# A change to a kernel

A Trainium2 kernel in raw Bass. Each change is traced through the code before it is run; then its result is given, and at the end why.

## The inputs

From the reference program:

~~~python
D_MODEL = 1024
BATCH = 1
SEQ = 512
DEPTH = 2
D_FF = 4 * D_MODEL
NORM_EPS = 1e-6
N_EVEN = (DEPTH + 1) // 2
N_ODD = DEPTH // 2
GDN_HEADS = 8
GDN_HEAD_DIM = 64
GDN_WIDTH = GDN_HEADS * GDN_HEAD_DIM
GDN_CONV = 4
GDN_CHUNK = 64
SC_WIDTH = D_MODEL - GDN_WIDTH
SC_CONV = 3
EVEN_IN = 4 * GDN_WIDTH + 2 * GDN_HEADS + 3 * SC_WIDTH
NSA_HEADS = 16
NSA_HEAD_DIM = D_MODEL // NSA_HEADS
NSA_KV_GROUPS = 4
NSA_HPG = NSA_HEADS // NSA_KV_GROUPS
NSA_KV_WIDTH = NSA_KV_GROUPS * NSA_HEAD_DIM
CMP_BLOCK = 32
CMP_STRIDE = 16
CMP_HIDDEN = 256
SEL_BLOCK = 64
N_SELECT = 16
WINDOW = 512
Q_BLOCK = 128
ODD_IN = NSA_HEADS * NSA_HEAD_DIM + 6 * NSA_KV_WIDTH + 3 * NSA_HEADS
ROPE_THETA = 500000.0
ROPE_DIM = NSA_HEAD_DIM // 4
N_HEADS = D_MODEL // 128
QK_NOPE_DIM = 64
QK_ROPE_DIM = 32
QK_HEAD_DIM = QK_NOPE_DIM + QK_ROPE_DIM
V_HEAD_DIM = 64
ATTN_WIDTH = N_HEADS * V_HEAD_DIM
Q_LORA_RANK = D_MODEL // 4
KV_LORA_RANK = D_MODEL // 4
ROPE_THETA_2 = 10000.0
N_BRANCHES = 2
def setup_inputs(seed=0):
    out = dict(first_inputs(seed))
    for name, value in second_inputs(seed + 1).items():
        if name != "x":
            out[name + "_2"] = value
    return out
def setup_inputs(seed=0):
    import zlib
    import numpy as np
    out = dict(_drawn_inputs(seed))
    spreads = {}
    factors = {'mix_norm': 4.146,
     'mlp_norm': 5.125,
     'final_norm': 5.281,
     'ev_o_norm': 8.0,
     'od_cmp_pos': 3.553,
     'norm_g_2': 4.035,
     'q_latent_g_2': 8.0,
     'kv_latent_g_2': 8.0,
     'w_uq_2': 3.502,
     'q_head_g_2': 8.0,
     'k_head_g_2': 8.0,
     'b_merge_2': 7.545}
    for name, (base, spread) in spreads.items():
        noise = np.random.default_rng([zlib.crc32(name.encode()), seed]).standard_normal(out[name].shape)
        drawn = base * np.exp(spread * noise) if base else spread * noise
        out[name] = jnp.asarray(drawn.astype(out[name].dtype))
    for name, factor in factors.items():
        out[name] = (out[name] * factor).astype(out[name].dtype)
    return out
~~~

## The kernel

This version passes the check below. Parts that the changes do not touch are left out, as marked.

~~~python
import numpy as np
from concourse import mybir
F32 = mybir.dt.float32
F32R = mybir.dt.float32r
BF16 = mybir.dt.bfloat16
ACT = mybir.ActivationFunctionType
ALU = mybir.AluOpType
AX = mybir.AxisListType.X
P = 128
T = 512
D = 1024
KT = D // P
NT = T // P
FF_PARTS = 8
RING = 3
# ... lines 16 to 41 left out
def columns(widths):
    at, out = 0, {}
    for name, width in widths:
        out[name] = (at, width)
        at += width
# ... lines 47 to 59 left out
AB_ROWS = 40
def rope_rows(theta, rot, base, width):
# ... lines 62 to 66 left out
    for r0 in range(base, P, width):
# ... lines 68 to 97 left out
def stream_of(inp):
# ... lines 99 to 126 left out
    ab = np.zeros((D, AB_ROWS), w.dtype)
    ab[:, 0:GDN_H], ab[:, 32:32 + GDN_H] = w[:, 2048:2056], w[:, 2056:2064]
    blocks.append(pad(np.concatenate([ab[k:k + P] for k in range(0, D, P)], 1), TILES * P))
# ... lines 130 to 162 left out
    for l in range(LAYERS2):
        w = inp["w_in_2"][l]
        cq, ckv, kpe, za, uf, zf, ga, gf = np.split(w, np.cumsum([256, 256, 32, 512, 512, 512, 1024]), axis=1)
# ... lines 166 to 282 left out
def plan_core():
    block, bank, split, beside, early = {}, {}, {}, {}, set()
# ... lines 285 to 296 left out
    def gemm(keys, blocks, pool=0, apart=False):
        nonlocal at
        if apart:
            early.update(keys[:-1])
        for key in keys:
            block[key] = (at, at + blocks - 1)
            use(key, pool)
        at += blocks
    def scratch(*key):
        use(key, 1)
    def splits(*keys):
        for key in keys:
            split[key] = len(split)
# ... lines 310 to 315 left out
    def each(name, *rest, n):
        for m in range(n):
            gemm([(name, *rest, m)], 1)
# ... lines 319 to 381 left out
    gemm([("ab",)], 1)
    for t, tile in enumerate(GDN_TILES):
        gemm([tile], 1)
# ... lines 385 to 393 left out
    for m in range(0, KT, 2):
        gemm([("outb", m), ("outb", m + 1)], 1, apart=True)
# ... lines 396 to 406 left out
    for m in range(0, KT, 2):
        gemm([("out", 0, m), ("out", 0, m + 1)], 1, apart=True)
# ... lines 409 to 413 left out
    gemm([("gl_gates",)], 1)
# ... lines 415 to 417 left out
    for key, half in NSA_FRONT:
# ... lines 419 to 421 left out
        else:
            gemm([key], 1)
    scratch("rcol")
    scratch("gateT")
    gemm([("ks", 1)], 1)
# ... lines 427 to 429 left out
    gemm([("v", tt) for tt in range(NT)], 4)
# ... lines 431 to 445 left out
    for l in range(LAYERS2):
# ... lines 447 to 449 left out
        gemm([("kpe", l, 0)], 1, pool=1)
        each("uf", l, n=4)
        for which in (1, 0):
            scratch("lat", l, which)
        splits(*[("cn", l, i) for i in LATENTS])
        gemm([("kn", l, i) for i in range(4)], 1, apart=True)
        gemm([("uq", l, n) for n in range(4)], 1, apart=True)
        gemm([("uq", l, n) for n in range(4, 6)], 1, apart=True)
        turn[0] += 2
        gemm([("v2", l, tt) for tt in range(NT)], 1, apart=True)
# ... lines 460 to 485 left out
    return block, bank, split, beside, early, at, sums
class Core:
    pass
def place(nc, c):
# ... lines 490 to 507 left out
    c.w_hi, at = put("w_hi", [P, RING, TILES * P], at, F32R)
    c.w_lo, at = put("w_lo", [P, RING, TILES * P], at, F32R)
# ... lines 510 to 532 left out
    c.h_hi, _ = put("h_hi", [P, KT, T], h, F32R)
    c.h_lo, _ = put("h_lo", [P, KT, T], h + 16384, F32R)
# ... lines 535 to 618 left out
    c.q_hi, _ = put("q_hi", [P, 4, T], a + 16384, F32R)
    odd = [put(f"u_odd_{i}", [P, 2, T // 2], o + 2048 * i)[0] for i in range(2)]
    o += 4096
    c.head_t, _ = put("head_t", [P, 2, T], a + 16384)
    far, o = put("prob2_far", [P, 2, T], o)
    near = [put(f"prob2_{i}", [P, 2, T], at_rstd + 4096 * i)[0] for i in range(2)]
    c.prob2 = [*near, far]
    c.u_odd = [odd[g // 2][:, g % 2, :] for g in range(FG)]
    c.k_pe_hi, o = put("k_pe_hi", [P, T], o, F32R)
    c.probT2, _ = put("probT2", [P, 2, 2, T], a + 8192)
    c.kpe, _ = put("kpe", [P, T], a + 8192 + 4096)
    c.k_root, _ = put("k_root", [P, 4, T], a)
    c.kn = [far[:, 0, :], far[:, 1, :], c.probT2[:, 0, 0, :], c.probT2[:, 0, 1, :]]
    assert o <= tail, o - tail
    place_gates(c, put, local, at_rstd, a)
    c.u_f, _ = put("u_f", [P, 4, T], a + 16384 + 8192)
def place_gates(c, put, local, at_rstd, a):
    far = local + 57344
    c.t2_hi, _ = put("t2_hi", [P, PAIRS, 4, HALF], local, F32R)
    low, o = put("t2_lo", [P, 3, 4, HALF], local + 40960, F32R)
    low_far, _ = put("t2_lo_far", [P, 1, 4, HALF], far, F32R)
    c.t2_lo = [low[:, i] for i in range(3)] + [low_far[:, 0]]
    c.w_hi_g, o = put("w_hi_g", [P, 2, 4 * SUM_BLOCK], local + 16384 + 512 - 4 * PAIR_SHIFT, F32R)
    c.w_lo_g, o = put("w_lo_g", [P, 2, 4 * SUM_BLOCK], o, F32R)
    o = (o + 63) // 64 * 64
    c.part_g, o = put("part_g", [P, 3, HALF], o)
    c.first_g, o = put("first_g", [P, 2, HALF], o)
    last, o = put("gated_last", [P, T], o)
    assert o <= local + 40960
    at = [at_rstd, at_rstd + 2048, local + 53248, local + 55296, at_rstd + 4096, at_rstd + 6144, far + 4096]
    c.gated = [put(f"gated_{m}", [P, T], offset)[0][:, :] for m, offset in enumerate(at)] + [last[:, :]]
    pairs = [(at[0], at[1]), (at[2], at[3]), (local, local + 4096), (local + 2048, local + 6144)]
    c.m_hi, c.m_lo = [[t[:, k, :] for k in range(4)] + [put(f"{name}_{k}", [P, T], offsets[part], F32R)[0][:, :]
                                                       for k, offsets in enumerate(pairs, 4)]
                      for part, (name, t) in enumerate((("m_hi", c.a_hi), ("m_lo", c.a_lo)))]
def sum_slots(c, i):
    return (c.w_hi_s, c.w_lo_s) if i < UP_SUMS else (c.w_hi_g, c.w_lo_g)
def add_semaphores(nc, ctx, c):
    def sem(name):
        return ctx.enter_context(nc.semaphore(name))
    c.raw_loaded = [sem(f"raw_loaded_{i}") for i in range(RING)]
    c.bank_filled = [sem(f"bank_filled_{i}") for i in range(8)]
    c.bank_read = [sem(f"bank_read_{i}") for i in range(8)]
    c.x_loaded = [sem(f"x_loaded_{i}") for i in range(4)]
    c.common_loaded = sem("common_loaded")
    c.params_loaded = sem("params_loaded")
    c.params_rest = sem("params_rest")
    c.phase0_loaded = sem("phase0_loaded")
    c.phase1_loaded = sem("phase1_loaded")
    c.phase2_loaded = sem("phase2_loaded")
    c.out_written = sem("out_written")
    c.w_hi_ready = sem("w_hi_ready")
    c.w_lo_ready = sem("w_lo_ready")
    c.block_used = sem("block_used")
    c.w21_ready = sem("w21_ready")
    c.weight_sums = sem("weight_sums")
    c.s_hi_ready = sem("s_hi_ready")
    c.s_lo_ready = sem("s_lo_ready")
    c.gained = sem("gained")
    c.t_ready = sem("t_ready")
    c.first_ready = sem("first_ready")
    c.relu_ready = sem("relu_ready")
    c.split_src = sem("split_src")
    c.merged = sem("merged")
    c.split_hi = sem("split_hi")
    c.split_lo = sem("split_lo")
    c.vector_step = sem("vector_step")
    c.scalar_step = sem("scalar_step")
    c.sq_ready = sem("sq_ready")
    c.sq_used = sem("sq_used")
    c.sq_lo_ready = sem("sq_lo_ready")
    c.masks_rounded = sem("masks_rounded")
    c.total_ready = sem("total_ready")
    c.total_hi_ready = sem("total_hi_ready")
    c.norm_sq = sem("norm_sq")
    c.norm_sum = sem("norm_sum")
    c.norm_ready = sem("norm_ready")
    c.rstd_ready = sem("rstd_ready")
    c.final_ready = sem("final_ready")
    c.gain_ready = sem("gain_ready")
    c.conv_ready = sem("conv_ready")
    c.silu_done = sem("silu_done")
    c.gate_ready = sem("gate_ready")
    c.sig_ready = sem("sig_ready")
    c.g_e_ready = sem("g_e_ready")
    c.g_ln_ready = sem("g_ln_ready")
    c.g_ready = sem("g_ready")
    c.egt_ready = sem("egt_ready")
# ... lines 707 to 763 left out
def program_tensor(pe, nc, c, block, bank, split, beside, early, sum_blocks):
    mm = nc.tensor.matmul
    ident, ones = c.common[:, 0:P], c.ones_r[:, :].bitcast(F32)
    sums = [0]
    def claim(key):
        b, n, _ = bank[key]
        if n:
            pe.wait_ge(c.bank_read[b], n)
        return c.psum[b]
# ... lines 773 to 784 left out
    def three(out, w_hi, w_lo, x_hi, x_lo, first, last, shared=False):
        mm(out, w_hi, x_lo, start=first, stop=False, skip_group_check=shared)
        mm(out, w_lo, x_hi, start=False, stop=False, skip_group_check=shared)
        return mm(out, w_hi, x_hi, start=False, stop=last, skip_group_check=shared)
    def gemm(key, x_hi, x_lo, tile0=0, needs=None, cols=T, view=None, beside=None, width=P):
        out = claim(key)[0:width, 0:cols]
        if view:
            out = view(out)
        for k in range(len(x_hi)):
            b, t = block[key][0] + (tile0 + k) // TILES, (tile0 + k) % TILES
            if k == 0 or t == 0:
                pe.wait_ge(c.w_lo_ready, b + 1)
            if needs:
                needs(k)
            w = slice(t * width, t * width + width)
            ins = three(out, c.w_hi[:, b % RING, w], c.w_lo[:, b % RING, w], x_hi[k], x_lo[k],
                        k == 0, k == len(x_hi) - 1)
            if t == TILES - 1:
                ins.then_inc(c.block_used, 1)
            elif key in early and k == len(x_hi) - 1:
                ins.then_inc(fill(key), 1)
            if beside:
                beside(k)
    def token_major(keys, x_hi, x_lo, n_in, needs=None, beside=None):
        outs = [claim(key) for key in keys]
        first, last = block[keys[0]]
        for k in range(n_in):
            b, half = first + k // 2, k % 2
            if half == 0:
                pe.wait_ge(c.w_lo_ready, b + 1)
            if needs:
                needs(k)
            w = slice(half * T, half * T + T)
            for tt in range(NT):
                t = slice(tt * P, tt * P + P)
                ins = three(outs[tt][:, :], x_hi[:, k, t], x_lo[:, k, t], c.w_hi[:, b % RING, w], c.w_lo[:, b % RING, w],
                            k == 0, k == n_in - 1)
            if half:
                ins.then_inc(c.block_used, 1)
# ... lines 824 to 826 left out
    def sum_rounded(key, over, n=1):
        out = claim(key)
# ... lines 829 to 835 left out
    def sum_squares(key, over, n=1, rows=P):
        out = claim(key)
# ... lines 838 to 842 left out
    def norm_sum(n):
        i = NORMS.index(n)
        out = claim(("ssq", n))
# ... lines 846 to 853 left out
    def parted(*key, first=0):
        return lambda k: pe.wait_ge(c.split_lo, split[(*key, first + k)] + 1)
    h_hi, h_lo = tiles(c.h_hi), tiles(c.h_lo)
    a_hi, a_lo = tiles(c.a_hi), tiles(c.a_lo)
    def seven(key, half, t_hi, t_lo, w_sums, free=None, ready=None):
        b = block[key][0] + half
        i_sum = sum_blocks.index(b)
        pe.wait_ge(c.w_lo_ready, b + 1)
        pe.wait_ge(c.s_lo_ready, i_sum + 1)
        for n, (_, w, x) in enumerate(SEVEN):
# ... lines 864 to 870 left out
            for k in range(2):
                i = 2 * half + k
                if ready and x < X_11:
                    pe.wait_ge(c.split_lo, split[(*ready, i)] + 1)
                if w < 4:
                    start = w * SUM_BLOCK + k * P - (PAIR_SHIFT if half or w != W_11 else 0)
                    cols = slice(start, start + P)
                    w_hi, w_lo = c.w_hi[:, b % RING, cols], c.w_lo[:, b % RING, cols]
                else:
                    cols = slice((w - 4) * SUM_BLOCK + k * P, (w - 4) * SUM_BLOCK + k * P + P)
                    w_hi, w_lo = w_sums[0][:, i_sum % 2, cols], w_sums[1][:, i_sum % 2, cols]
                if x < X_11:
                    x_hi, x_lo = t_hi[i][:, x, :], t_lo[i][:, x, :]
                else:
                    row, t = 2 * i + (x > X_11), slice(HALF if x == X_22 else 0, T if x == X_22 else HALF)
                    x_hi, x_lo = c.h_hi[:, row, t], c.h_lo[:, row, t]
                mm(out, w_hi, x_lo, start=half == k == n % 2 == 0, stop=False, skip_group_check=True)
                mm(out, w_lo, x_hi, start=False, stop=False, skip_group_check=True)
                ins = mm(out, w_hi, x_hi, start=False, stop=half == k == 1, skip_group_check=True)
            if n == len(SEVEN) - 1:
                ins.then_inc(c.block_used, 1)
            elif half and n % 2:
                ins.then_inc(c.bank_filled[bnk], 1)
    def up_pair(layer, part, g):
        first = (part, g) == UP_PAIRS[0]
        def free(bnk):
            if first:
                pe.wait_ge(c.split_lo, split[("a", layer, int(bnk < 2), bnk)] + 1)
            elif bnk % 2 == 0:
                before = ("a", layer, part, bnk // 2) if g else ("a", layer, part - 1, 2 + bnk // 2)
                pe.wait_ge(c.split_lo, split[before] + 1)
        for half in range(2):
            seven(("up", layer, part, g), half, [c.t_hi[:, i] for i in range(PAIRS)], [c.t_lo[:, i] for i in range(PAIRS)],
                  (c.w_hi_s, c.w_lo_s), free, ("t", 2 * layer + 1) if first else None)
    def down(layer, part, g):
        if g == 0:
            pe.wait_ge(c.split_lo, split[("a", layer, part, NT - 1)] + 1)
        x_hi, x_lo = [tiles(t, NT, part % 2 * NT) for t in (c.a_hi, c.a_lo)]
        for m in range(NT * g, NT * g + NT):
            gemm(("down", layer, part, m), x_hi, x_lo, tile0=m % 2 * NT)
    def mlp(layer):
        n = 2 * layer + 1
        for part, m in FIRST_TILES[:NT]:
            gemm(("tile", layer, part, m), h_hi, h_lo, needs=parted("h", n) if m == 0 else None)
            if m == 0:
                norm_sum(n)
        for part in range(1, FF_PARTS + 1):
            for g in range(2):
                if (part, g) < UP_PAIRS[0]:
                    for m in range(2):
                        pe.wait_ge(c.split_lo, split[("a", layer, 0, m)] + 1)
                        gemm(("tile", layer, part, m), h_hi, h_lo)
# ... lines 923 to 929 stand in the diff
    low, high = pair
    AT = [(c.AT0, c.AT1)[h // 4][:, h % 4, :] for h in range(GDN_H)]
    def gates(key):
        out = claim(key)
        if key[0] == "gT":
            pe.wait_ge(c.g_ready, 1)
            for ch in range(NT):
                ins = nc.tensor.transpose(out[:, AB_ROWS * ch:AB_ROWS * ch + AB_ROWS], c.ab_row[0:AB_ROWS, chunks[ch]],
                                          ident[0:AB_ROWS, 0:AB_ROWS])
        elif key[0] == "gc":
            read(("gT",))
            ins = mm(out[:, 0:32], k0["triu"], c.tok[:, 0, :], start=True, stop=True)
        elif key[0] == "gl":
            read(("gc",))
            ins = mm(out[:, 0:32], ident[:, P - 1:P].to_broadcast([P, P]), c.tok[:, 2, :], start=True, stop=True)
        elif key[0] == "gcr":
            for ch in range(NT):
                ins = nc.tensor.transpose(out[0:8, chunks[ch]], c.tok[:, 2, 8 * ch:8 * ch + 8], ident)
        ins.then_inc(fill(key), 1)
    def grams(name, p):
        keys = [(name, 2 * p + s) for s in range(2)]
        outs = [claim(key) for key in keys]
        read(("l2", 4 + p))
        if name == "qk":
            read(("l2", p))
        for t in chunks:
            for s, r in enumerate(pair):
                ins = mm(outs[s][:, t], c.qkv[r, 4 + p, t], c.qkv[r, p if name == "qk" else 4 + p, t], start=True, stop=True)
                if t is chunks[-1]:
                    ins.then_inc(fill(keys[s]), 1)
    def turned(key, i):
        out = claim(key)
        if key[0] == "vt":
            read(("qkv", i))
        for t in chunks:
            ins = nc.tensor.transpose(out[:, t], c.qkv[:, i, t], ident)
        ins.then_inc(fill(key), 1)
    blocks_of = [(s, ch, 4 * s + ch) for ch in range(NT) for s in range(2)]
    def inverse_64(p):
        keys = [("y5", p, a) for a in range(2)]
        outs = [claim(key) for key in keys]
# ... lines 971 to 980 left out
    def inverse_64_out(p):
        keys = [("d5", p, a) for a in range(2)]
        outs = [claim(key) for key in keys]
# ... lines 984 to 994 left out
    def inverse_128(p):
        out = claim(("y6", p))
# ... lines 997 to 1000 left out
    def inverse_128_out(p):
        out = claim(("d6", p))
# ... lines 1003 to 1008 left out
    def solved_values(p):
        out = claim(("u", p))
# ... lines 1011 to 1015 left out
    def solved_keys(p):
        out = claim(("w", p))
# ... lines 1018 to 1048 left out
    for t, tile in enumerate(GDN_TILES):
        gemm(tile, h_hi, h_lo, beside=beside_tile(t))
# ... lines 1051 to 1056 left out
    def short_half(m):
        gemm(("outb", m), a_hi[4:8], a_lo[4:8], tile0=4 * (m % 2), needs=parted("yb") if m == 0 else None)
# ... lines 1059 to 1066 left out
    def step_state(ch):
        out = claim(("ds", ch))
# ... lines 1069 to 1078 left out
    claim(("o", 0))
# ... lines 1080 to 1082 left out
    for ch in range(1, NT):
# ... lines 1084 to 1087 left out
        out = claim(("ws", ch))
# ... lines 1089 to 1091 left out
        out = claim(("o", ch))
# ... lines 1093 to 1106 left out
    def solved(k):
        pe.wait_ge(c.split_lo, split[("ya", NT - 1)] + 1)
    for m in range(KT):
        gemm(("out", 0, m), a_hi[0:4], a_lo[0:4], tile0=4 * (m % 2), needs=solved if m == 0 else None)
    mlp(0)
    gemm(("gl_gates",), h_hi, h_lo, needs=parted("h", 2))
    norm_sum(2)
    def block_hidden(key, half):
        n, kv, b = 5 * N_CMP, key[1], block[key][half]
        out = c.psum[bank[key][0]] if half else claim(key)
        both = out[:, 0:2 * n].rearrange("p (b g c) -> p b g c", b=2, g=5)
        if not half:
            parted("kc", kv)(1)
        pe.wait_ge(c.w_lo_ready, b + 1)
        for t in range(TILES):
            w, at = slice(t * P, t * P + P), t * KC_RUN + half
            mm(both, c.w_hi[:, b % RING, w], c.kc[:, :, kv, :, at:at + N_CMP], start=half == t == 0, stop=half == 1 and t == TILES - 1,
               skip_group_check=True)
            ins = mm(both[:, 0], c.w_lo[:, b % RING, w], c.kc[:, 0, kv, :, at:at + N_CMP], start=False,
                     stop=half == 1 and t == TILES - 1, skip_group_check=True)
        ins.then_inc(c.block_used, 1)
    for name in ("kc", "vc"):
        for i in range(2):
            gemm((name, i), h_hi, h_lo)
    for key, half in NSA_FRONT:
        if key[0] == "cmp1":
            block_hidden(key, half)
        else:
            gemm(key, h_hi, h_lo)
    out = claim(("rcol",))
    pe.wait_ge(c.norm_ready, NORMS.index(2) + 1)
    for tt in range(NT):
        ins = mm(out[:, tt:tt + 1], c.norm[0:1, NORMS.index(2) % 2, tt * P:tt * P + P], ones[0:1, 0:1], start=True, stop=True)
    ins.then_inc(fill(("rcol",)), 1)
    out = claim(("gateT",))
    pe.wait_ge(c.gate_ready, 1)
    for tt in range(NT):
        ins = nc.tensor.transpose(out[:, 48 * tt:48 * tt + 48], c.gate_row[0:48, tt * P:tt * P + P], ident[0:48, 0:48])
    ins.then_inc(fill(("gateT",)), 1)
    pa = {n: c.params[:, a:a + w] for n, (a, w) in PARAMS.items()}
    out = claim(("kcb",))
# ... lines 1148 to 1150 left out
        ins = mm(out[:, 0:P], pa["cmp_k_w2"][:, k * P:k * P + P], c.hid_k[:, k, :], start=k == 0, stop=k == 1)
    ins.then_inc(fill(("kcb",)), 1)
    gemm(("ks", 1), h_hi, h_lo)
    out = claim(("vcb",))
# ... lines 1155 to 1161 left out
    def block_scores(qt):
        out = claim(("sc", qt))
# ... lines 1164 to 1171 left out
    for qt in range(NT):
        block_scores(qt)
        if qt < 2:
            gemm(("kw", qt), h_hi, h_lo)
    def beside_values(k):
        for name, i in BESIDE_V[k]:
            out = claim(("pcT", i))
# ... lines 1179 to 1182 left out
    token_major([("v", tt) for tt in range(NT)], c.h_hi, c.h_lo, KT, beside=beside_values)
# ... lines 1184 to 1186 left out
    def block_values(j):
        outs[j] = claim(("o1", j))
# ... lines 1189 to 1239 left out
    for m in range(KT):
        gemm(("out", 1, m), a_hi, a_lo, needs=(lambda k: read(("o1", k))) if m == 0 else None)
    mlp(1)
    k2 = {n: c.phase2[:, a:a + w] for n, (a, w) in PHASE2.items()}
    for l in range(LAYERS2):
        for name, n in (("ckv", 2), ("cq", 2), ("kpe", 1), ("uf", 4)):
            for i in range(n):
                gemm((name, l, i), h_hi, h_lo, needs=parted("h", 4 + l) if name == "ckv" and i == 0 else None)
# ... lines 1248 to 1251 left out
                if name == "uf" and i < 2:
                    at, out = sums[0], claim(("lat", l, 1 - i))
# ... lines 1254 to 1257 left out
        out = claim(("hs2", l, "rope"))
# ... lines 1259 to 1262 left out
        for i in range(4):
            gemm(("kn", l, i), cn_hi[2:4], cn_lo[2:4], tile0=2 * i, needs=parted("cn", l, first=2) if i == 0 else None)
        if l == 0:
            pe.wait_ge(c.phase2_loaded, 16)
        for h in range(6):
            gemm(("uq", l, h), cn_hi[0:2], cn_lo[0:2], tile0=2 * h if h < 4 else 2 * h - 4, needs=parted("cn", l) if h == 0 else None)
# ... lines 1269 to 1271 left out
        def query_sums(first, last):
            if not q_sums:
                q_sums.append(claim(("hs2", l, "q"))[:, 0:NT * MLA_H].rearrange("p (n h) -> p n h", n=NT))
# ... lines 1275 to 1284 left out
        pe.wait_ge(c.w_lo_ready, b + 1)
        for tt in range(NT):
            out, t = claim(("v2", l, tt)), slice(tt * P, tt * P + P)
            for k in range(2):
                w = slice(k * T, k * T + T)
                ins = three(out[:, :], c.cn_hi[:, 2 + k, t], c.cn_lo[:, 2 + k, t], c.w_hi[:, b % RING, w], c.w_lo[:, b % RING, w],
                            k == 0, k == 1)
            ins.then_inc(fill(("v2", l, tt)) if tt < NT - 1 else c.block_used, 1)
# ... lines 1293 to 1322 left out
        def values(n):
            j, qt = MLA_ITEMS[n]
            if qt == 0:
                outs[j] = claim(("o2", l, j))
# ... lines 1327 to 1342 left out
        for z in range(8):
            gemm((("za", "zf")[z // 4], l, z % 4), h_hi, h_lo, beside=lambda k: first_items(z, k))
# ... lines 1345 to 1355 left out
                values(2 * q - 2)
        pe.wait_ge(c.u_even_ready, (FG + 1) * (l + 1))
        for g in range(FG):
            for k in range(FK):
                key, t = ("dd", l, g, k), slice(k * P, k * P + P)
                out = claim(key)
                if g == k == 0:
                    mm(out[:, HALF:HALF + 2 * FG], k2["dft_d"][:, 0:P], c.u_ends, start=True, stop=True)
                mm(out[:, 0:P], c.u_f[:, g, 1 + k * P:1 + k * P + P], k2["dft_d"][:, 0:P], start=True, stop=True)
                mm(out[:, P:2 * P], c.u_odd[g][:, t], k2["dft_d"][:, P:2 * P], start=True, stop=True).then_inc(fill(key), 1)
        outs = [claim(("f", l, g)) for g in range(FG)]
        b = block[("f", l, 0)][0]
        pe.wait_ge(c.w_lo_ready, b + 1)
        for g in range(FG):
            for k in range(FK):
                read(("dd", l, g, k))
                for part in range(2):
                    t, w, d = [slice(at, at + n) for at, n in ((part * HALF, HALF), (k * T + part * HALF, HALF), (part * P, P))]
                    ins = three(outs[g][:, t], c.d_hi[:, k, g, d], c.d_lo[:, k, g, d], c.w_hi[:, b % RING, w], c.w_lo[:, b % RING, w],
                                k == part == 0, k == FK - 1, shared=True)
                if k == FK - 1:
                    ins.then_inc(fill(("f", l, g)) if g < FG - 1 else c.block_used, 1)
        def merged(branch, p):
            for m in (2 * p, 2 * p + 1):
                def needs(k):
                    if p == 0:
                        pe.wait_ge((c.oa_lo, c.rows_lo)[branch], 4 * l + k + 1)
                    elif branch and k == 0:
                        pe.wait_ge(c.split_lo, split[("m", l, m - 2)] + 1)
                gemm(("y", l, branch, m), a_hi[4 * branch:4 * branch + 4], a_lo[4 * branch:4 * branch + 4], tile0=4 * (m % 2), needs=needs)
        for p in range(PLAIN_GATES):
            for m in (2 * p, 2 * p + 1):
                gemm(("ga", l, m), h_hi, h_lo)
            merged(0, p)
        for n, (branch, p) in enumerate(GATE_PAIRS):
            for half in range(2):
                seven(("gate", l, branch, p), half, [c.t2_hi[:, i] for i in range(PAIRS)], c.t2_lo, (c.w_hi_g, c.w_lo_g),
                      ready=None if n else ("t2", l))
            merged(branch, p)
        for m in range(KT):
# ... lines 1396 to 1402 stand in the diff
        return
    key = {1: ("out", 0, k), 2: ("down", 0, FF_PARTS - 1, k), 3: ("out", 1, k), "final": ("down", 1, FF_PARTS - 1, k),
           5: ("out2", 0, k)}[n]
    b, use, _ = bank[key]
    eng.wait_ge(c.bank_read[b], use + 1)
def norm_gain(c, pa, n, k):
    if n == "final":
        return c.tiny[:, 24 + k:25 + k]
    name, first = {0: ("mix_norm", 0), 1: ("mlp_norm", 0), 2: ("mix_norm", KT), 3: ("mlp_norm", KT), 5: ("norm2", KT)}[n]
    return pa[name][:, first + k:first + k + 1]
def by_phase(row):
    return row.rearrange("p (h c) -> p h c", h=8)
def block_positions(pa):
    return pa["cmp_pos"].rearrange("p (c h) -> p h c", c=2)
def source_numbers(split):
    return {key: n for n, key in enumerate(k for k in split if k[0] == "cn")}
def program_scalar(act, nc, c, block, bank, split, beside, early, n_blocks, sums, squares_behind):
    f = nc.scalar.activation
    source = source_numbers(split)
    pa = {n: c.params[:, a:a + w] for n, (a, w) in PARAMS.items()}
    eps = pa["eps"]
    count = {"w": 0, "w21": 0, "s_hi": 0, "sq": 0, "used": 0, "rstd": 0, "step": 0, "norm_sq": 0}
    reader = [None, None]
    def weights(upto):
        while count["w"] <= min(upto, n_blocks - 1):
            b = count["w"]
            act.wait_ge(c.raw_loaded[b % RING], 16 * (b // RING + 1))
            if b >= RING:
                act.wait_ge(c.block_used, b - RING + 1)
            n = TILES * (P if b else AB_ROWS)
            if b in sums:
                w21(b)
                sums_hi(b)
            cols = slice(0, n)
            if b in sums:
                end = 4 * SUM_BLOCK if sums.index(b) % 2 else 3 * SUM_BLOCK
                cols, to = slice(SUM_BLOCK, end), slice(SUM_BLOCK - PAIR_SHIFT, end - PAIR_SHIFT)
                ins = f(c.w_hi[:, b % RING, to], c.raw[:, b % RING, cols], ACT.Copy)
                cols = slice(end, n)
            if cols.start < n:
                ins = f(c.w_hi[:, b % RING, cols], c.raw[:, b % RING, cols], ACT.Copy)
            ins.then_inc(c.w_hi_ready, 1)
            count["w"] += 1
    def w21(b):
# ... lines 1447 to 1456 left out
        elif i >= UP_SUMS and (i - UP_SUMS) % (2 * len(GATE_PAIRS)) == 0:
            act.wait_ge(c.split_lo, split[("t2", (i - UP_SUMS) // (2 * len(GATE_PAIRS)), PAIRS - 1)] + 1)
        f(c.psum[SUM_BANKS[0]][:, 0:SUM_BLOCK], c.raw[:, b % RING, 0:SUM_BLOCK], ACT.Copy).then_inc(c.w21_ready, 1)
    def sums_hi(b):
# ... lines 1461 to 1465 left out
        if i > 1:
            act.wait_ge(c.block_used, sums[i - 2] + 1)
        f(sum_slots(c, i)[0][:, i % 2, :], c.pairs[SUM_BANKS[0] // 2][:, :, :].rearrange("p b t -> p (b t)"), ACT.Copy).then_inc(c.s_hi_ready, 1)
    def product(key):
# ... lines 1470 to 1472 left out
        act.wait_ge(c.block_used, block[key][1] + 1)
# ... lines 1474 to 1502 left out
    def log_mean(dst, key, width, n=1, rows=P):
        count["used"] += n
        act.wait_ge(c.sq_used, count["used"])
        f(dst, c.psum[bank[key][0]][0:rows, :], ACT.Ln, bias=eps[0:rows, :], scale=1.0 / width).then_inc(release(key), 1)
    def rstds(keys, width, n=1):
        outs = [c.rstd[:, (count["rstd"] + i) % 2, :] for i in range(len(keys))]
        for key, out in zip(keys, outs):
            log_mean(out, key, width, n)
# ... lines 1511 to 1514 left out
    def hi(key, dst, after=None):
# ... lines 1516 to 1519 left out
        f(dst, c.stage[:, split[key] % 3, :], ACT.Copy).then_inc(c.split_hi, 1)
# ... lines 1521 to 1538 left out
    def norm_hi(n, k):
        f(c.h_hi[:, k, :], c.x[:, k, :], ACT.Copy, scale=norm_gain(c, pa, n, k)).then_inc(c.split_hi, 1)
# ... lines 1541 to 1560 left out
    def mlp(layer):
        norm_n = 2 * layer + 1
        tile, first_pair = [block[("tile", layer, *key)][0] for key in FIRST_TILES], block[("up", layer, *UP_PAIRS[0])][0]
        def gained(i):
            if i:
                act.wait_ge(c.split_lo, split[("t", norm_n, i - 1)] + 1)
# ... lines 1567 to 1570 left out
        def input_sums_hi(i):
            act.wait_ge(c.t_ready, layer * PAIRS + i + 1)
            f(c.t_hi[:, i, :, :].rearrange("p b t -> p (b t)"),
              c.pairs[INPUT_BANKS[0] // 2][:, :, :].rearrange("p b t -> p (b t)"), ACT.Copy).then_inc(c.split_hi, 1)
        def squared(part, m, b):
# ... lines 1576 to 1578 left out
            f(y[:, :], y[:, :], ACT.Square).then_inc(c.split_hi, 1)
# ... lines 1580 to 1587 left out
        gained(2)
        squared(0, 0, 0)
        squared(0, 1, 1)
        input_sums_hi(2)
        weights(tile[5])
        gained(3)
        squared(0, 2, 2)
        input_sums_hi(3)
        weights(tile[5] + 1)
        squared(0, 3, 3)
        w21(first_pair)
        weights(tile[5] + 2)
        sums_hi(first_pair)
        squared(1, 0, 0)
        w21(first_pair + 1)
        weights(first_pair)
        squared(1, 1, 1)
        sums_hi(first_pair + 1)
        weights(first_pair + 1)
        for n, (part, g) in enumerate(UP_PAIRS):
            key, down = ("up", layer, part, g), block[("down", layer, part - 1, NT * g)][0]
            ahead = block[("up", layer, *UP_PAIRS[n + 1])][0] if n + 1 < len(UP_PAIRS) else None
            weights(down)
            if ahead:
                w21(ahead)
            weights(down + 1)
            if ahead:
                sums_hi(ahead)
            f(c.first[:, n % 2, :], filled((*key, 0))[:, 0:HALF], ACT.Copy).then_inc(c.first_ready, 1)
            if ahead:
                w21(ahead + 1)
                weights(ahead)
            squared(part, 2 * g, 0)
            squared(part, 2 * g + 1, 2)
            if ahead:
                sums_hi(ahead + 1)
                weights(ahead + 1)
        products_before_norm((2, "final")[layer], "down", layer, FF_PARTS - 1)
    act.dma_start(c.params[:, 0:PARAMS_FIRST], c.in_params[:, 0:PARAMS_FIRST]).then_inc(c.params_loaded, 16)
    act.wait_ge(c.params_loaded, 16)
# ... lines 1628 to 1634 stand in the diff
    weights(1)
    for k in range(KT):
        if k == 3:
            weights(2)
        norm_square(0, k)
    weights(3)
    act.wait_ge(c.common_loaded, 16)
    f(c.ones_r[:, :], c.common[:, P:2 * P], ACT.Copy).then_inc(c.masks_rounded, 1)
    act.wait_ge(c.phase0_loaded, 16)
    f(c.blk64_r[:, :], c.phase0[:, PHASE0["blk64"][0]:PHASE0["blk64"][0] + P], ACT.Copy).then_inc(c.masks_rounded, 1)
    norm_root(0)
    act.wait_ge(c.params_rest, 16)
    weights(4)
    act.wait_ge(c.g_e_ready, 1)
    step(f(c.e_row[ab, :], c.e_row[ab, :], ACT.Exp, scale=-1.0))
    f(c.e_row[ab, :], c.e_row[ab, :], ACT.Ln, bias=c.ones_r[ab, 0:1].bitcast(F32)).then_inc(c.g_ln_ready, 1)
    def head_roots(*tiles):
        outs = [c.psum[bank[("l2", i)][0]][:, :] for i in tiles]
        for out in outs:
            count["used"] += 1
            act.wait_ge(c.sq_used, count["used"])
            ins = f(out, out, ACT.Ln, bias=eps, scale=1.0)
        step(ins)
        for out in outs:
            f(out, out, ACT.Exp, scale=-0.5).then_inc(c.l2_root, 1)
    def head_square(i):
        read(("qkv", i))
        if i < 4:
            square_parts(c.qkv[:, i, :], i // 2)
        else:
            square(c.qkv[:, i, :])
    def beside_tile(t):
        for k in range(KT):
            for key in BESIDE.get((t, k), ()):
                if key[0] == "gcr":
                    read(key)
                    act.dma_start(c.row_dram[0:GDN_H, :], c.gc_row[0:GDN_H, :]).then_inc(c.row_saved, 16)
                elif key[0] == "vt":
                    f(c.vtok[:, :, :].rearrange("p n d -> p (n d)"), filled(key)[:, :], ACT.Copy).then_inc(release(key), 1)
                    if key[1] == 0:
# ... lines 1675 to 1776 left out
    def step_hi(ch):
        key, cols = ("ya", ch), slice(ch * P, ch * P + P)
        read(("o", ch))
        f(c.a_hi[:, 0:4, cols], c.stage[:, split[key] % 3, :].rearrange("p (a i) -> p a i", a=4), ACT.Copy).then_inc(c.split_hi, 1)
# ... lines 1781 to 1804 left out
    for kv in range(2):
        f(by_phase(c.kc_hi[:, kv, 4, :])[:, :, 0:2], block_positions(pa), ACT.Copy).then_inc(c.kc_hi_ready, 1)
        for i in range(2):
# ... lines 1808 to 1810 left out
            tile = c.stage[:, split[key] % 3, :]
# ... lines 1812 to 1815 left out
            ins.then_inc(c.split_hi, 1)
# ... lines 1817 to 1849 left out
        ins = f(c.kcb[rows, :, s, :], src, ACT.Copy)
# ... lines 1851 to 1889 left out
    act.wait_ge(c.block_used, block[("v", 0)][1] + 1)
# ... lines 1891 to 1919 left out
    for l in range(LAYERS2):
# ... lines 1921 to 2043 left out
        def inputs(i):
# ... lines 2045 to 2048 left out
            else:
                act.wait_ge(c.split_lo, split[("t2", l, i - 2)] + 1)
            f(c.psum[banks[1]][:, HALF:T], c.h_hi[:, 2 * i, HALF:T].bitcast(F32), ACT.Copy).then_inc(c.gained, 1)
        def inputs_hi(i):
            act.wait_ge(c.t_ready, 2 * PAIRS + l * PAIRS + i + 1)
            f(c.t2_hi[:, i, :, :].rearrange("p b t -> p (b t)"),
              c.pairs[GATE_INPUT_BANKS[i][0] // 2][:, :, :].rearrange("p b t -> p (b t)"), ACT.Copy).then_inc(c.split_hi, 1)
# ... lines 2056 to 2058 left out
        def merged_hi(m):
            act.wait_ge(c.merged, l * KT + m + 1)
            f(c.m_hi[m], c.psum[bank[("y", l, 1, m)][0]][:, :], ACT.Copy).then_inc(c.split_hi, 1)
# ... lines 2062 to 2130 left out
def program_vector(dve, nc, c, block, bank, split, early, sums):
    v = nc.vector
    tt_op, stt = v.tensor_tensor, v.scalar_tensor_tensor
    source = source_numbers(split)
# ... lines 2135 to 2137 left out
    def product(key):
        if key in early:
            return filled(key)
        dve.wait_ge(c.block_used, block[key][1] + 1)
# ... lines 2142 to 2159 left out
    def stage(key, writes=True):
        if writes and split[key] >= 3:
            dve.wait_ge(c.split_lo, split[key] - 2)
        return c.stage[:, split[key] % 3, :]
    def lo(key, hi, dst):
        dve.wait_ge(c.split_hi, split[key] + 1)
        tt_op(dst, stage(key, False), hi.bitcast(F32), ALU.subtract).then_inc(c.split_lo, 1)
    def norm_lo(n, k):
        h = 4 if n == "final" else n
        dve.wait_ge(c.split_hi, split[("h", h, k)] + 1)
        stt(c.h_lo[:, k, :], c.x[:, k, :], norm_gain(c, pa, n, k), c.h_hi[:, k, :].bitcast(F32), ALU.mult, ALU.subtract)\
            .then_inc(c.split_lo, 1)
# ... lines 2172 to 2229 left out
    def pair_outputs(key, n, first, parts):
# ... lines 2231 to 2245 left out
        dve.wait_ge(c.block_used, block[key][0] + 2)
        tt_op(bank_2[:, left], bank_3[:, left], u3, ALU.add).then_inc(release((*key, 3)), 1)
    def mlp(layer, next_norm):
# ... lines 2249 to 2260 left out
        def input_sums_lo(i):
            dve.wait_ge(c.split_hi, split[("t", norm_n, i)] + 1)
            hi_part, lo_part = [t[:, i, :, :].rearrange("p b t -> p (b t)") for t in (c.t_hi, c.t_lo)]
            tt_op(lo_part, c.pairs[INPUT_BANKS[0] // 2][:, :, :].rearrange("p b t -> p (b t)"), hi_part.bitcast(F32), ALU.subtract)                .then_inc(c.split_lo, 1)
        def rectified(b):
            stt(c.psum[b][:, :], c.psum[b][:, :], 0.0, r, ALU.max, ALU.mult).then_inc(c.relu_ready, 1)
        def squared_lo(part, m, b):
            dve.wait_ge(c.split_hi, split[("a", layer, part, m)] + 1)
            at = part % 2 * NT + m
            tt_op(c.a_lo[:, at, :], c.psum[b][:, :], c.a_hi[:, at, :].bitcast(F32), ALU.subtract).then_inc(c.split_lo, 1)
# ... lines 2271 to 2330 left out
    ab = slice(0, AB_ROWS)
    x_row, e_row = c.ab_row[ab, :], c.e_row[ab, :]
    key = ("ab",)
    tt_op(x_row, product(key)[ab, :], r[ab, :], ALU.mult).then_inc(release(key), 1)
    read(key)
    step(v.tensor_scalar(x_row, x_row, pa["ab_sign"][ab, :], pa["dt_bias"][ab, :], ALU.mult, ALU.add))
# ... lines 2337 to 2359 left out
    def beside_tile(t, steps):
        for k in steps:
            for key in BESIDE.get((t, k), ()):
                if key[0] == "gT":
                    out = filled(key)[:, 0:NT * AB_ROWS].rearrange("p (n e) -> p n e", e=AB_ROWS)
# ... lines 2365 to 2460 left out
    for t, tile in enumerate(GDN_TILES):
# ... lines 2462 to 2483 left out
        if t == 0:
# ... lines 2485 to 2487 left out
            v.tensor_scalar(x_row, x_row, c.tiny[ab, 0:1], -1.0, ALU.mult, ALU.mult).then_inc(c.g_ready, 1)
# ... lines 2489 to 2511 left out
    def step_lo(ch):
        key, cols = ("ya", ch), slice(ch * P, ch * P + P)
        dve.wait_ge(c.split_hi, split[key] + 1)
        tt_op(c.a_lo[:, 0:4, cols], tiles_of(stage(key, False), 4), c.a_hi[:, 0:4, cols].bitcast(F32), ALU.subtract)\
            .then_inc(c.split_lo, 1)
# ... lines 2517 to 2557 left out
    for n in range(5):
# ... lines 2559 to 2562 left out
        if n:
# ... lines 2564 to 2569 left out
            dve.wait_ge(c.split_hi, split[key] + 1)
# ... lines 2571 to 2577 left out
            ins.then_inc(c.split_lo, 1)
# ... lines 2579 to 2684 left out
    for l in range(LAYERS2):
# ... lines 2686 to 2820 left out
        def inputs(i):
            left, right = slice(0, HALF), slice(HALF, T)
            b, d = [c.psum[n] for n in GATE_INPUT_BANKS[i]]
            (high_1, high_2), (low_1, low_2) = [[t[:, 2 * i + n, :].bitcast(F32) for n in range(2)] for t in (c.h_hi, c.h_lo)]
# ... lines 2825 to 2837 left out
        def inputs_lo(i):
            dve.wait_ge(c.split_hi, split[("t2", l, i)] + 1)
            hi_part, lo_part = [t.rearrange("p b t -> p (b t)") for t in (c.t2_hi[:, i], c.t2_lo[i])]
            tt_op(lo_part, c.pairs[GATE_INPUT_BANKS[i][0] // 2][:, :, :].rearrange("p b t -> p (b t)"), hi_part.bitcast(F32), ALU.subtract)\
                .then_inc(c.split_lo, 1)
# ... lines 2843 to 2857 left out
        def merged_lo(m):
            dve.wait_ge(c.split_hi, split[("m", l, m)] + 1)
            tt_op(c.m_lo[m], c.psum[bank[("y", l, 1, m)][0]][:, :], c.m_hi[m].bitcast(F32), ALU.subtract).then_inc(c.split_lo, 1)
# ... lines 2861 to 2895 left out
            if branch and p:
                merged_lo(2 * p - 2)
                merged_lo(2 * p - 1)
            if ahead:
                weight_sums_lo(at + 3)
            pair_outputs(key, (2 * len(UP_PAIRS)) + l * len(GATE_PAIRS) + n, c.first_g[:, n % 2, :], [c.part_g[:, i, :] for i in range(3)])
            for i in range(2):
                read((*key, 2 * i + 1))
                gate_rooted(branch, 2 * p + i, (*key, 2 * i), c.psum[2 * i])
            if ahead:
                weight_sums(at + 4)
            gated(branch, 2 * p)
            if ahead:
                weight_sums_lo(at + 4)
            gated(branch, 2 * p + 1)
        merged_lo(KT - 2)
        merged_lo(KT - 1)
        if l < LAYERS2 - 1:
            sums_before_norm(5 + l, "out2", l)
        else:
            for m in range(KT):
                add_to_x(("out2", l, m), m)
def rope_keys_hi(c, l):
    return [c.k_pe_hi[:, :], c.norm_r[:, 1 - NORMS.index(4 + l) % 2, :]]
def squares_before(l):
    return 8 + 4 + l * (4 + 1 + 4 + 6)
def build(nc, in_x, in_weights, in_common, in_phase0, in_phase1, in_phase2, in_params, out):
    from contextlib import ExitStack
    block, bank, split, beside, early, n_blocks, sums = plan_core()
    assert in_weights.shape[0] == n_blocks, (in_weights.shape, n_blocks)
    ctx = ExitStack()
    with ctx:
        c = Core()
        c.in_common, c.in_phase0, c.in_phase1, c.in_phase2, c.in_params = in_common, in_phase0, in_phase1, in_phase2, in_params
        place(nc, c)
        c.pairs = [ctx.enter_context(nc.psum_tensor(f"banks{2 * i}", [P, 2, T], F32)) for i in range(4)]
        c.ld_dram, c.inv_dram, c.invT_dram = [nc.dram_tensor(name, [P, BASE * BASE], F32)[:, :]
                                              for name in ("ld_dram", "inv_dram", "invT_dram")]
        c.row_dram = nc.dram_tensor("row_dram", [2 * GDN_H, T], F32)[:, :]
        c.psum = [c.pairs[i // 2][:, i % 2, :] for i in range(8)]
        add_semaphores(nc, ctx, c)
# ... lines 2937 to 2945 stand in the diff
                sp.dma_start(c.raw[:, b, :], in_weights[b]).then_inc(c.raw_loaded[b], 16)
            sp.dma_start(c.common[:, :], c.in_common).then_inc(c.common_loaded, 16)
            sp.dma_start(c.params[:, PARAMS_FIRST:], c.in_params[:, PARAMS_FIRST:]).then_inc(c.params_rest, 16)
            sp.dma_start(c.phase0[:, :], c.in_phase0).then_inc(c.phase0_loaded, 16)
            for b in range(RING, n_blocks):
                sp.wait_ge(c.w_lo_ready, b - RING + 1)
                sp.dma_start(c.raw[:, b % RING, :], in_weights[b]).then_inc(c.raw_loaded[b % RING], 16)
            for m in range(KT):
                bnk, use, _ = bank[("out2", LAYERS2 - 1, m)]
                sp.wait_ge(c.bank_read[bnk], use + 1)
                sp.dma_start(out[m * P:m * P + P, :], c.x[:, m, :]).then_inc(c.out_written, 16)
            sp.wait_ge(c.out_written, 16 * KT)
        squares_behind = []
        @blocks.scalar
        def _(act):
            program_scalar(act, nc, c, block, bank, split, beside, early, n_blocks, sums, squares_behind)
        @blocks.gpsimd
        def _(pool):
            def low_part(slot, first, end, shift):
                to = slice(first - shift, end - shift)
                return nc.gpsimd.tensor_tensor(c.w_lo[:, slot, to], c.raw[:, slot, first:end],
                                               c.w_hi[:, slot, to].bitcast(F32), ALU.subtract)
            def square_low(i):
                pool.wait_ge(c.sq_ready, i + 1)
                nc.gpsimd.tensor_tensor(c.sq_lo[:, i % 2, :], c.sq[:, i % 2, :], c.sq_hi[:, i % 2, :].bitcast(F32), ALU.subtract)\
                    .then_inc(c.sq_lo_ready, 1)
            def attention_low(l, j):
                pool.wait_ge(c.oa_hi, 4 * l + j + 1)
                nc.gpsimd.tensor_tensor(c.a_lo[:, j, :], c.stage[:, j % 3, :], c.a_hi[:, j, :].bitcast(F32), ALU.subtract)\
                    .then_inc(c.oa_lo, 1)
            def rows_gate(l, g):
                key, y = ("f", l, g), c.u_f[:, g, :]
                pool.wait_ge(c.bank_read[bank[key][0]], bank[key][1] + 1)
                pool.wait_ge(c.z_ready, 2 * l + 2)
                nc.gpsimd.tensor_tensor(y, y, c.z_f[:, g, :], ALU.mult).then_inc(c.rows_gated, 1)
            def rows_low(l, g):
                pool.wait_ge(c.rows_hi, l * FG + g + 1)
                nc.gpsimd.tensor_tensor(c.a_lo[:, 4 + g, :], c.u_f[:, g, :], c.a_hi[:, 4 + g, :].bitcast(F32),
                                        ALU.subtract).then_inc(c.rows_lo, 1)
            first_gate = {block[("ga", l, 0)][0]: l for l in range(LAYERS2)}
            for b in range(n_blocks):
# ... lines 2987 to 2996 left out
                pool.wait_ge(c.w_hi_ready, b + 1)
                n, end = TILES * (P if b else AB_ROWS), 0
# ... lines 2999 to 3003 left out
                ins.then_inc(c.w_lo_ready, 1)
        @blocks.vector
        def _(dve):
            program_vector(dve, nc, c, block, bank, split, early, sums)
        @blocks.tensor
        def _(pe):
            program_tensor(pe, nc, c, block, bank, split, beside, early, sums)
def kernel(**inputs):
# ... lines 3012 to 3015 left out
    arrays = {
        "in_x": np.ascontiguousarray(inp["x"][0].T), "in_weights": stream_of(inp), "in_common": common, "in_phase0": phase0,
# ... lines 3018 to 3025 left out
~~~

## The check

Each version is built for the chip and then run in the instruction-level simulator with its race detector on. The run must end, and the outputs must be finite and agree with the reference within bounds. A version can fail by a data race, a semaphore race, a deadlock, NaN or inf, wrong values, a read of memory that it has not written, or a refusal by the build. The simulator fills memory that was never written with NaN and refuses most reads of bytes that still belong to an earlier tile.

## Change 1, to the kernel above

~~~diff
--- before.py
+++ after.py
@@ -923,7 +923,18 @@
                 elif part < FF_PARTS:
                     up_pair(layer, part, g)
                 down(layer, part - 1, g)
-    gemm(("ab",), h_hi, h_lo, needs=parted("h", 0), width=AB_ROWS)
+    out = claim(("ab",))[0:AB_ROWS, :]
+    pe.wait_ge(c.w_hi_ready, 1)
+    for k in range(KT):
+        w = slice(k * AB_ROWS, k * AB_ROWS + AB_ROWS)
+        pe.wait_ge(c.split_hi, split[("h", 0, k)] + 1)
+        mm(out, c.w_hi[:, 0, w], h_hi[k], start=k == 0, stop=False)
+        pe.wait_ge(c.split_lo, split[("h", 0, k)] + 1)
+        mm(out, c.w_hi[:, 0, w], h_lo[k], start=False, stop=False)
+    pe.wait_ge(c.w_lo_ready, 1)
+    for k in range(KT):
+        ins = mm(out, c.w_lo[:, 0, k * AB_ROWS:k * AB_ROWS + AB_ROWS], h_hi[k], start=False, stop=k == KT - 1)
+    ins.then_inc(c.block_used, 1)
     k0 = {n: c.phase0[:, a:a + w] for n, (a, w) in PHASE0.items()}
     chunks = [slice(ch * P, ch * P + P) for ch in range(NT)]
     pair = [slice(64 * s, 64 * s + 64) for s in range(2)]
@@ -1396,7 +1407,7 @@
             gemm(("out2", l, m), c.m_hi, c.m_lo, needs=parted("m", l) if m == 0 else None)
 def x_final(eng, c, bank, n, k):
     if n == 0:
-        eng.wait_ge(c.x_loaded[k // 2], 16)
+        eng.wait_ge(c.x_loaded[k // 2], 32 if k == 1 else 16)
         return
     if n == 4:
         eng.wait_ge(c.final_ready, k + 1)
@@ -1628,7 +1639,7 @@
     ab = slice(0, AB_ROWS)
     f(c.tiny[ab, 0:1], pa["a_log"][ab, :], ACT.Exp)
     for k in range(KT):
-        if k == 2:
+        if k == 1:
             weights(0)
         x_final(act, c, bank, 0, k)
         norm_hi(0, k)
@@ -2937,9 +2948,11 @@
         blocks = ctx.enter_context(nc.Block())
         @blocks.sync
         def _(sp):
-            for i in range(KT // 2):
-                if i == 1:
+            for k in range(2):
+                sp.dma_start(c.x[:, k, :], in_x[k * P:(k + 1) * P, :]).then_inc(c.x_loaded[0], 16)
+                if k == 0:
                     sp.dma_start(c.raw[:, 0, 0:TILES * AB_ROWS], in_weights[0][:, 0:TILES * AB_ROWS]).then_inc(c.raw_loaded[0], 16)
+            for i in range(1, KT // 2):
                 sp.dma_start(c.x[:, 2 * i:2 * i + 2, :], in_x[2 * i * P:2 * (i + 1) * P, :].rearrange("(k p) t -> p k t", p=P))\
                     .then_inc(c.x_loaded[i], 16)
             for b in range(1, RING):
~~~

### Trace

1. The hunks in order.
- `program_tensor`: the `gemm(("ab",), ...)` call becomes an open loop. It touches the bank of `("ab",)`, `c.w_hi`/`c.w_lo` slot 0, `h_hi`, `h_lo`, and waits on `w_hi_ready`, `split_hi`, `split_lo`, `w_lo_ready`; it increments `block_used`.
- `x_final`: for `n == 0` the wait is `32 if k == 1 else 16` on `x_loaded[k // 2]`.
- `program_scalar`: `weights(0)` moves from `k == 2` to `k == 1`.
- Sync block: the load of x tiles 0 and 1 splits into two DMAs, both on `x_loaded[0]`, with the `raw` block 0 load between them. Pairs 1 to 3 keep one DMA each.

2. PE loop, accumulation. Old `three` per k issued `w_hi*x_lo`, `w_lo*x_hi`, `w_hi*x_hi`. The new order issues `w_hi*h_hi[k]` and `w_hi*h_lo[k]` for k = 0..7, then eight `w_lo*h_hi[k]`. That is 24 products, the same set. `start=k == 0` is true only on the very first matmul, and `stop=k == KT - 1` only on the very last. All go to one output, rows 0:40 and 512 columns of one bank. The PSUM page of the Trainium skill says one `first_mm` clears the bank's bits and the later ones add. No other matmul is issued on PE between them. The sum is right up to rounding order.

3. PE loop, operands. Width 40, k = 7 gives columns 280:320, and block 0 is loaded as `TILES * AB_ROWS` columns. The old `gemm` sliced `t * width` the same way with `b % RING` = 0 and incremented `block_used` at `t == TILES - 1`; with one increment and eight input tiles this agrees if block 0 is one block, and `gemm([("ab",)], 1)` says one. Shapes: `w_hi` [128, 40] stationary, `h_hi[k]` [128, 512] moving, output [40, 512]. Types are F32R as before. These operands are legal.

4. PE waits. Is `c.w_hi` slot 0 written before k = 0? ScalarE's `ins.then_inc(c.w_hi_ready, 1)` in `weights(0)` follows its copy, and PE waits for 1. Is `h_hi[0]` written? `norm_hi` increments `split_hi` after writing `c.h_hi[:, k, :]`; PE waits `split[("h", 0, k)] + 1`. `h_lo[k]`: `norm_lo` increments `split_lo` after its write, and PE waits for that count. `w_lo` slot 0: Pool's `ins.then_inc(c.w_lo_ready, 1)` for b = 0, and PE waits for 1 before the third product. All closed by producer increments.

5. Does the slot survive? Block 3 overwrites `w_hi` slot 0 under `act.wait_ge(c.block_used, b - RING + 1)` = 1, and the only increment to 1 is on the last matmul. PE completes matmuls in program order, per the Trainium skill's TensorE page. The consumer of the bank, `product(("ab",))`, waits `block_used` at `block[key][1] + 1` = 1 and also meets the last matmul. Closed.

6. Deadlock through `weights(0)` at k = 1? ScalarE does `norm_hi(0, 0)`, then waits `raw_loaded[0]` ≥ 16. The sync queue issues x tile 0, then `raw` block 0, then x tile 1, with no waits among them. ScalarE then goes on with k = 1..7. PE's first product needs `w_hi_ready` 1 and `split_hi` for k = 0, both supplied without PE. Vector's `norm_lo` waits only for `split_hi`. Pool's block 0 needs `w_hi_ready` 1. No cycle appears in the printed lines.

7. x loads. The first trip sends `c.x[:, 0, :]` from rows 0:128, then raw; the second sends `c.x[:, 1, :]` from rows 128:256. The remaining loop runs i = 1, 2, 3 and covers tiles 2 to 7. Bytes are complete and no range is written twice. `raw_loaded[0]` has one load up to 16, unchanged; its next load, b = 3, is behind `sp.wait_ge(c.w_lo_ready, 1)`.

8. `x_loaded[0]` values. The two x DMAs each do `.then_inc(c.x_loaded[0], 16)`, so the final value is 32. For k = 1 the wait is 32, which needs both in full; that is sound. For k = 2, `x_loaded[1]` gets 16 from one DMA; sound.

9. For k = 0 the wait is `x_loaded[0] >= 16`. Which increments can meet it? Both DMAs are issued from SP with nothing waited on between them: the lines between are only the raw `dma_start`. The Trainium skill's DMA page states that a DMA's 16 is counted by engines finishing independently, that completion is not FIFO per issuing queue, and that two DMAs in flight sharing one semaphore let a wait for the first pass on the second's early increments. For example, ten increments from tile 0 and six from tile 1 make 16 while six engines' shares of `c.x[:, 0, :]` are still in flight.

10. Could ordering elsewhere make the second DMA later than the wait? The second issue depends on no semaphore, so it can be in flight before the first completes. ScalarE then runs `norm_hi(0, 0)`, reading `c.x[:, 0, :]`, on an ambiguous count. Does the raw DMA between them act as a barrier? It carries its own semaphore and nothing waits on it on the sync queue. The pre-change code had one DMA per `x_loaded[i]`, so its 16 was unambiguous. The suspicion stands: a wait for 16 is reachable by different increments.

11. The same fault seen as memory: the write to `c.x[:, 0, :]` is not ordered before the read by `norm_hi(0, 0)`. The cause is the shared semaphore, and the shared count is what a checker sees at the wait itself. `out_written` shares a semaphore across eight DMAs too, but its sole wait is for the total `16 * KT`, which is unambiguous, unlike the partial 16 here.

12. Weighing. The PE rewrite, the earlier `weights(0)` and the coverage of x all close. The partial wait on `x_loaded[0]` does not: two unordered DMAs feed it and one waiter expects the first alone. It is present in the program on every schedule and is met at the start of the kernel. The forecast is a failure as a semaphore race, with a data race on x tile 0 as its second face.

Verdict before the run: it fails with a semaphore race (chance of passing: 6 in 100).

### Result

The version failed with a semaphore race.

~~~text
SemaphoreRace: Activation (I-836) waits for semaphore $119 x_loaded_0 >= 16, which can be met by SP (I-188) (incremented it to 16) and also by SP (I-190) (incremented it to 32): on hardware the wait may pass after either.
~~~

## Trying a fix

Step 9 found it: ScalarE's wait `x_loaded_0 >= 16` for k = 0 can pass on the load behind SP's I-188 or I-190, whose increments total 32. Tile 1 needs its own semaphore; an SP wait between the loads would hold back the later issues.

~~~diff
--- before.py
+++ after.py
@@ -660,5 +660,5 @@
     c.bank_filled = [sem(f"bank_filled_{i}") for i in range(8)]
     c.bank_read = [sem(f"bank_read_{i}") for i in range(8)]
-    c.x_loaded = [sem(f"x_loaded_{i}") for i in range(4)]
+    c.x_loaded = [sem(f"x_loaded_{i}") for i in range(5)]
     c.common_loaded = sem("common_loaded")
     c.params_loaded = sem("params_loaded")
@@ -1408,5 +1408,5 @@
 def x_final(eng, c, bank, n, k):
     if n == 0:
-        eng.wait_ge(c.x_loaded[k // 2], 32 if k == 1 else 16)
+        eng.wait_ge(c.x_loaded[4 if k == 1 else k // 2], 16)
         return
     if n == 4:
@@ -2950,5 +2950,5 @@
         def _(sp):
             for k in range(2):
-                sp.dma_start(c.x[:, k, :], in_x[k * P:(k + 1) * P, :]).then_inc(c.x_loaded[0], 16)
+                sp.dma_start(c.x[:, k, :], in_x[k * P:(k + 1) * P, :]).then_inc(c.x_loaded[4 * k], 16)
                 if k == 0:
                     sp.dma_start(c.raw[:, 0, 0:TILES * AB_ROWS], in_weights[0][:, 0:TILES * AB_ROWS]).then_inc(c.raw_loaded[0], 16)
~~~

Each of the five x semaphores now gets 16 from one DMA: index 0 for tile 0, 4 for tile 1, and 1 to 3 for the pairs. Every wait in `x_final` names the load of its own tile, so 16 has one source. One more semaphore is allocated; the semaphore limit is likely not reached. A left-out wait that expects tile 1 on `x_loaded[0]` is the main risk, with a second fault hidden in the PE loop behind it. Chance of passing: 88 in 100.

The patched version passed the check.

The run confirms that semaphore 4 for tile 1 removes the message; no chip run was made. The patch cures the fault and gives up no overlap; its cost is one semaphore. "Every wait in `x_final`" holds only for `n == 0`: later norms wait on `final_ready` or `bank_read`. The semaphore limit and a left-out wait were guesses at unprinted lines; the pass bears neither risk out. No run tested the `("ab",)` loop alone.

## Why change 1 failed

The rule comes from the Trainium skill's DMA page: a load's 16 is counted by engines that finish independently, so two loads in flight on one semaphore can let a wait for one share pass before the first load has landed. Before the change, each `x_loaded[i]` had one DMA. A run on a chip could give wrong values: `norm_hi(0, 0)` could read parts of `c.x[:, 0, :]` not yet loaded.

The trace in hindsight. Step 9 decided it, and step 10 rightly ruled out the raw load as a barrier. Step 8's arithmetic also holds for the `k == 1` wait.

Step 11's data race on x tile 0 is the same fault's second face; the message does not report it. The patched version passes with the open `("ab",)` loop and the earlier `weights(0)` in place, which agrees with steps 2 to 7 in the simulator.

To carry over. When two DMAs feed one semaphore, as after a split, check every wait below their total: with both in flight, a wait for the first share may be met by the second. Give each its own semaphore, wait for the total, or order the second load after that wait or after the first load has landed.
